# A change to a kernel

A Trainium2 kernel in raw Bass. Each change is traced through the code before it is run; then its result is given, and at the end why.

## The inputs

From the reference program:

~~~python
D_MODEL = 1024
BATCH = 1
SEQ = 128
DEPTH = 1
DEC_BATCH = 1
DEC_SEQ = 512
PAST_LEN = 128
GRID_W = 64
N_FOUR_GROUPS = 4
FOUR_GROUP = 128
FOUR_W = N_FOUR_GROUPS * FOUR_GROUP
N_HEADS = 4
HEAD_K = 128
HEAD_V = 128
HGRN_K_W = N_HEADS * HEAD_K
HGRN_V_W = N_HEADS * HEAD_V
D_FF = 2816
CHUNK = 32
N_MOD = 9
EPS = 1e-6
IN_COLS = FOUR_W + 3 * HGRN_K_W + 2 * HGRN_V_W + 2 * D_MODEL
kernel_name = "hybrid_fnet_hgrn2_macaron_diffusion_step"
_drawn_inputs = setup_inputs
def setup_inputs(seed: int = 0) -> dict:
    key = jax.random.key(seed)
    ks = jax.random.split(key, 17)
    n = jax.random.normal
    f32 = jnp.float32
    return {
        "x_prompt": n(ks[0], (BATCH, SEQ, D_MODEL), f32),
        "x_sample": n(ks[1], (DEC_BATCH, DEC_SEQ, D_MODEL), f32),
        "state_hgrn": 0.5 * n(ks[2], (DEC_BATCH, DEPTH, 2, N_HEADS, HEAD_K, HEAD_V), f32),
        "c": n(ks[3], (DEC_BATCH, D_MODEL), f32),
        "c_ctx": n(ks[4], (D_MODEL,), f32),
        "w_mod": 0.5 * D_MODEL ** -0.5 * n(ks[5], (DEPTH, D_MODEL, N_MOD * D_MODEL), f32),
        "b_mod": 0.01 * n(ks[6], (DEPTH, N_MOD * D_MODEL), f32),
        "norm_pre": 1.0 + 0.05 * n(ks[7], (DEPTH, 3, D_MODEL), f32),
        "norm_post": 1.0 + 0.05 * n(ks[8], (DEPTH, 3, D_MODEL), f32),
        "ffn_w_in": D_MODEL ** -0.5 * n(ks[9], (DEPTH, 2, D_MODEL, 2 * D_FF), f32),
        "ffn_w_out": D_FF ** -0.5 * n(ks[10], (DEPTH, 2, D_FF, D_MODEL), f32),
        "w_in": D_MODEL ** -0.5 * n(ks[11], (DEPTH, D_MODEL, IN_COLS), f32),
        "w_four": FOUR_W ** -0.5 * n(ks[12], (DEPTH, FOUR_W, D_MODEL), f32),
        "hgrn_gain": 1.0 + 0.05 * n(ks[13], (DEPTH, HGRN_V_W), f32),
        "w_hgrn": HGRN_V_W ** -0.5 * n(ks[14], (DEPTH, HGRN_V_W, D_MODEL), f32),
        "w_out": D_MODEL ** -0.5 * n(ks[15], (DEPTH, D_MODEL, D_MODEL), f32),
        "lb_logits": 0.5 * n(ks[16], (DEPTH + 1, 2, HGRN_K_W), f32),
    }
def setup_inputs(seed=0):
    import zlib
    import numpy as np
    out = dict(_drawn_inputs(seed))
    spreads = {}
    factors = {'state_hgrn': 8.0, 'norm_post': 3.451, 'hgrn_gain': 6.248}
    for name, (base, spread) in spreads.items():
        noise = np.random.default_rng([zlib.crc32(name.encode()), seed]).standard_normal(out[name].shape)
        drawn = base * np.exp(spread * noise) if base else spread * noise
        out[name] = __import__('jax').numpy.asarray(drawn.astype(out[name].dtype))
    for name, factor in factors.items():
        out[name] = (out[name] * factor).astype(out[name].dtype)
    return out
~~~

## The kernel

This version passes the check below. Parts that the changes do not touch are left out, as marked.

~~~python
import concourse.bass as bass
from concourse import mybir
P = 128
D = 1024
KT = D // P
# ... lines 6 to 11 stand in the diff
NH = 4
NMOD = 9
EPS = 1e-6
TB = T * 4
W_IN_GATES = 3072
fp32 = mybir.dt.float32
# ... lines 18 to 32 left out
MOD_LATE = NMOD * D // 512 - MOD_EARLY
# ... lines 34 to 38 left out
class Phase:
    def __init__(self, slabs, dmas, bodies, kinds):
        self.base, self.raw0, self.bodies, self.kinds = slabs, list(dmas), bodies, kinds
        self.per = len(kinds)
        self.raw_per = [16 * sum(k for n, k in enumerate(kinds) if n % 2 == s) for s in (0, 1)]
    def slab(self, body, pos):
        return body * self.per + (self.base + pos)
    def raw_need(self, body, pos):
        body, pos = body + pos // self.per, pos % self.per
        s = pos % 2
        within = 16 * sum(k for n, k in enumerate(self.kinds[:pos + 1]) if n % 2 == s)
# ... lines 50 to 58 left out
def hybrid_step_kernel(nc, x_prompt, x_sample, state_hgrn, c, c_ctx, w_mod, b_mod, norm_pre, norm_post,
                       ffn_w_in, ffn_w_out, w_in, w_four, hgrn_gain, w_hgrn, w_out, lb_logits,
                       t_const, t_dft, t_mask, y_prompt, y_sample, new_state):
    PLAN, NSLAB = plan()
    top = [(nc.sbuf_base + 31) // 32 * 32]
    def place(name, shape, dtype, at=None):
        size = mybir.dt.size(dtype)
        for n in shape[1:]:
            size *= n
        if at is None:
            at = top[0]
            top[0] = (at + size + 31) // 32 * 32
        return nc.alloc_sbuf_tensor_at(name, shape, dtype, offset=at)
    XT = place("XT", [P, KT, T], fp32)
# ... lines 73 to 75 left out
    Y = place("Y", [P, KT, T], fp32, at=h_at)
    mid_at = top[0]
    Mhi = place("Mhi", [P, FT, T], fp32r)
    Mlo = place("Mlo", [P, FT, T], fp32r)
    raw = [place(f"raw{s}", [P, KT, P], fp32) for s in (0, 1)]
    Whi = [place(f"Whi{s}", [P, KT, P], fp32r) for s in (0, 1)]
    Wlo = [place(f"Wlo{s}", [P, KT, P], fp32r) for s in (0, 1)]
# ... lines 83 to 97 stand in the diff
    xtok = place("xtok", [P, NCH, D], fp32, at=tile_at(0))
# ... lines 99 to 112 stand in the diff
    UT = [place(f"UT{g}", [P, NCH, P], fp32, at=tile_at(18 + 4 * g)) for g in range(NH)]
    VRI = [place(f"VRI{g}", [P, 2, T], fp32, at=tile_at(n)) for g, n in enumerate((32, 34, 37, 40))]
    DFTS = place("DFTS", [P, 512], fp32, at=tile_at(36))
    DFTL = [[place(f"DFTL{part}{a}", [P, 512], fp32, at=tile_at(16 + 8 * part + 4 * (a // 2) + a % 2))
             for a in range(4)] for part in range(2)]
    QD = place("QD", [P, 2, NH, T], fp32, at=tile_at(8))
    KD = place("KD", [P, 2, NH, T], fp32, at=tile_at(16))
    FD = place("FD", [P, 2, NH, T], fp32, at=tile_at(24))
    VT = place("VT", [P, NCH, 512], fp32, at=tile_at(32))
# ... lines 122 to 128 stand in the diff
    SO = place("SO", [P, 2, P], fp32, at=tile_at(40) + 8192)
    Ohi = place("Ohi", [P, NH, T], fp32r, at=tile_at(8))
    Olo = place("Olo", [P, NH, T], fp32r, at=tile_at(12))
    MGhi = place("MGhi", [P, KT, T], fp32r, at=tile_at(16))
    MGlo = place("MGlo", [P, KT, T], fp32r, at=tile_at(24))
    PP = [nc.alloc_psum_tensor(f"PP{n}", [P, 2, 512], fp32) for n in range(4)]
    def halves(n):
        return PP[n][:, :, 0:HALF]
    def flat(n):
        return PP[n][:, :, :].rearrange("p a b -> p (a b)")
    def two(ap):
        return ap.rearrange("p (a b) -> p a b", a=2)
    sems = {}
    def sem(name):
        if name not in sems:
            sems[name] = nc.alloc_semaphore(name)
        return sems[name]
# ... lines 146 to 149 left out
    def level_ap(tensor, hd, first, tokens, h):
        base = tensor[:, 0, hd, first:first + tokens]
# ... lines 152 to 159 left out
    def pair_of(hd, lev):
        return 2 + (hd + lev) % 2
# ... lines 162 to 164 left out
    def _(sp):
# ... lines 166 to 178 left out
        def load(ph, body, pos, parts, first=False):
            if not first:
                sp.wait_ge(lo_done, ph.slab(body, pos) - 1)
            for k0, kn, src in parts:
                sp.dma_start(raw[pos % 2][:, k0:k0 + kn, :], src).then_inc(raw_full[pos % 2], 16)
        def col(ap, start):
            return ap[:, :, bass.ds(start, P)]
        def ffn_in_pair(ph, w, j, first=False):
            load(ph, j, 0, [(0, KT, col(w, j * P))], first)
            load(ph, j, 1, [(0, KT, col(w, j * P + DFF))], first)
        def load_mod(i, s):
            sp.dma_start(modl[s][:, :, :], wm[:, :, bass.ds(i * 512, 512)]).then_inc(sem(f"modl_in{s}"), 16)
        def load_ffn_in(f):
            ph = PLAN[f"ffn{f}_in"]
            w = ffn_w_in[0, f].rearrange("(k p) n -> p k n", p=P)
            if f == 0:
                ffn_in_pair(ph, w, 0, first=True)
# ... lines 196 to 209 left out
        def load_ffn_out(f):
            ph = PLAN[f"ffn{f}_out"]
            w = ffn_w_out[0, f].rearrange("(k p) n -> p k n", p=P)
            with sp.Fori(0, ph.bodies) as j:
                for n2 in range(2):
                    for s, (k0, kn) in enumerate(OUT_SPLIT):
# ... lines 216 to 220 left out
        with sp.Fori(0, ph.bodies) as hp:
            for a in range(2):
                for n, first_col in enumerate(HEAD_COLS):
# ... lines 224 to 231 left out
        with sp.Fori(0, ph.bodies) as j:
            for n2 in range(2):
                at = j * 2 * P + n2 * P
                load(ph, j, 3 * n2, [(0, KT, col(wi, at + W_IN_GATES))])
                load(ph, j, 3 * n2 + 1, [(0, KT, col(wi, at + (W_IN_GATES + D)))])
# ... lines 237 to 252 left out
    def _(pool):
        def split_lo(first, count):
            with pool.Fori(0, count // 2) as j:
                for s in range(2):
                    pool.wait_ge(hi_done, j * 2 + (first + s + 1))
                    nc.gpsimd.tensor_tensor(Wlo[s][:, :, :], raw[s][:, :, :], Whi[s][:, :, :].bitcast(fp32),
                                            ALU.subtract).then_inc(lo_done, 1)
        def boundary(b):
            for n in POOL_TILES:
                pool.wait_ge(sem("y_scaled"), b * KT + n + 1)
                nc.gpsimd.tensor_tensor(XT[:, n, :], XT[:, n, :], BT[n % 6][:, :], ALU.add)\
                    .then_inc(sem("x_new_pool"), 1)
        first = 0
        for b, name in enumerate(("mix_heads", "ffn1_in", None)):
            until = PLAN[name].base + 2 if name else NSLAB
            split_lo(first, until - first)
            boundary(b)
            first = until
    @block.tensor
    def _(pe):
        mm = nc.tensor.matmul
        def slab(ph, body, pos, rhs, outs, k_total=KT, first_slab=True, last_slab=True):
# ... lines 275 to 277 left out
            last = None
            for k, ((hi, lo), out) in enumerate(zip(rhs, outs)):
# ... lines 280 to 282 left out
                for a, (w, x) in enumerate(((Whi[s], hi), (Whi[s], lo), (Wlo[s], hi))):
                    for half in range(2):
                        last = mm(PP[out][:, half, 0:HALF], w[:, k, :], x[:, half * HALF:(half + 1) * HALF],
                                  start=first_slab and seen == 0 and a == 0,
                                  stop=last_slab and seen == n - 1 and a == 2)
            last.then_inc(slab_done, 1)
        def first_slabs(ph, b):
            for s in range(2):
                pe.wait_ge(lo_done, ph.slab(0, s) + 1)
            for k in range(KT):
                pe.wait_ge(sem("h_ready"), b * KT + k + 1)
                hi, lo = h_tiles[k]
                for s in range(2):
                    for a, (w, x) in enumerate(((Whi[s], hi), (Whi[s], lo), (Wlo[s], hi))):
                        for half in range(2):
                            m = mm(PP[s][:, half, 0:HALF], w[:, k, :], x[:, half * HALF:(half + 1) * HALF],
                                   start=k == 0 and a == 0, stop=k == KT - 1 and a == 2)
# ... lines 300 to 310 stand in the diff
        pe.wait_ge(sem("const_in"), 16)
        pe.wait_ge(sem("rows_in"), 16 * 7)
        transpose(PP[2][:, 0, 0:120], rowsA[:, :]).then_inc(sem("vec_T"), 1)
        transpose(PP[2][:, 1, 0:36], rowsB[:, :]).then_inc(sem("vec_T"), 1)
        pe.wait_ge(sem("x_in"), 32)
        pe.wait_ge(sem("ones_set"), 2)
        def mod_slab(w, vec, first=False):
            for k in range(KT):
                q = k % 4
                m = mm(PP[3][32 * q:32 * q + 32, 0, :], vec(k), w[:, k, :], start=first and k < 4,
                       stop=k >= 4, skip_group_check=not first)
            m.then_inc(sem("mod_mm"), 1)
        def fold_mod(i, rows):
            pe.wait_ge(sem("modrow"), i + 1)
            for q in range(4):
                at = i * P + q * 32
                m = mm(PP[3][:, 1, at:at + 32], rows[:, q * P:(q + 1) * P], ident[:, P:P + 32],
                       start=True, stop=True)
            m.then_inc(sem("mod_fold"), 1)
        for n in range(KT):
            if n >= 2:
                pe.wait_ge(sem("x_sq"), n - 1)
            for ch in range(NCH):
                m = transpose(flat(n % 2)[:, ch * P:(ch + 1) * P], xtok[:, ch, n * P:(n + 1) * P])
# ... lines 335 to 348 stand in the diff
            def step(j, mod=None, first=False):
                if mod is not None:
                    jj, s = mod
                    pe.wait_ge(sem(f"modl_in{s}"), jj * 16 + 16)
                    pe.wait_ge(sem("sw_set"), j + 1)
                    mod_slab(modl[s], lambda k: SW[s][:, k, :], first)
                if first:
# ... lines 356 to 358 left out
                pe.wait_ge(sem("hid_ready"), j + (f * FT + 1))
                slab(ph, j, 1, h_tiles, [1] * KT)
            first_slabs(ph, 2 * f)
            if f == 0:
                pe.wait_ge(sem("modrow"), 1)
                step(0, (0, 0), first=True)
# ... lines 365 to 375 left out
        def ffn_out(f, y0):
            ph = PLAN[f"ffn{f}_out"]
            with pe.Fori(0, ph.bodies) as j:
                for n2 in range(2):
                    pe.wait_ge(sem("y_sq"), j * 2 + (y0 + n2 + 1))
                    for s, (k0, kn) in enumerate(OUT_SPLIT):
                        pe.wait_ge(sem("mid_lo"), f * FT + k0 + kn + 1)
                        slab(ph, j, 3 * n2 + s, [(Mhi[:, k, :], Mlo[:, k, :]) for k in range(k0, k0 + kn)],
# ... lines 384 to 390 stand in the diff
                    if n >= 2:
                        pe.wait_ge(sem("out_tile"), n - 1)
                    for ch in range(NCH):
                        m = transpose(flat(n % 2)[:, ch * P:(ch + 1) * P], XT[:, n, ch * P:(ch + 1) * P])
                    m.then_inc(sem("out_T"), 1)
# ... lines 396 to 402 stand in the diff
        heads, first = PLAN["mix_heads"], PLAN["mix_heads"].base
        def quarter(i, part):
            s = i % 2
            if part == 0:
                pe.wait_ge(lo_done, first + i + 1)
                pe.wait_ge(sem("t_free"), i + 1)
            for k in (2 * part, 2 * part + 1):
                hi, lo = h_tiles[k]
                for a, (w, x) in enumerate(((Whi[s], hi), (Whi[s], lo), (Wlo[s], hi))):
                    for half in range(2):
                        m = mm(PP[s][:, half, 0:HALF], w[:, k, :], x[:, half * HALF:(half + 1) * HALF],
# ... lines 414 to 416 left out
        def token_major(i):
            s = i % 2
            pe.wait_ge(sem("t_ready"), i + 1)
            for ch in range(NCH):
                m = transpose(flat(s)[:, ch * P:(ch + 1) * P], TT[s][:, ch * P:(ch + 1) * P])
            m.then_inc(sem("tok_T"), 1)
        def diagonal(hd):
            pe.wait_ge(sem("ks_ready"), hd + 1)
            if hd:
                pe.wait_ge(sem("o_std"), hd)
            for ch in range(NCH):
                cols = slice(ch * P, (ch + 1) * P)
                m = mm(flat(pair_of(hd, 0))[:, cols], KX[0][:, cols], QD[:, 0, hd, cols], start=True, stop=True)
            m.then_inc(sem("lev_mm"), 1)
        def level(hd, lev):
            pe.wait_ge(sem("kx_ready"), 7 * hd + lev)
            pe.wait_ge(sem("upd_done"), 8 * hd + lev)
            if lev == 1:
                if hd:
                    pe.wait_ge(sem("o_full"), hd)
# ... lines 437 to 440 left out
            for ch in range(NCH):
                m = mm(flat(pair_of(hd, lev))[:, ch * P:(ch + 1) * P], KX[lev % 2][:, ch * P:(ch + 1) * P],
                       level_ap(QD, hd, ch * P, P, 1 << (lev - 1)), start=True, stop=True)
            m.then_inc(sem("lev_mm"), 1)
        def keys_to_tokens(hd):
            pe.wait_ge(sem("upd_done"), 8 * hd + 8)
            pe.wait_ge(sem("at_done"), 7 * hd + 6)
            for e, (d, ch) in enumerate(KEYS):
                m = transpose(flat(pair_of(hd, 0))[:, e * P:(e + 1) * P], KD[:, d, hd, ch * P:(ch + 1) * P])
            m.then_inc(sem("kT"), 1)
        def key_values(hd):
            pe.wait_ge(sem("ktok"), hd + 1)
            pe.wait_ge(sem("t_free"), 5 * hd + 4 + 2)
            pe.wait_ge(sem("at_done"), 7 * hd + 7)
            for e, (d, ch) in enumerate(KEYS):
                m = mm(flat(pair_of(hd, 1))[:, e * P:(e + 1) * P], KTOK[:, e, :], VT[:, ch, hd * P:(hd + 1) * P],
                       start=True, stop=True)
            m.then_inc(sem("kv_mm"), 1)
        def outputs(hd):
            pe.wait_ge(sem("sv_done"), hd + 1)
            for ch in range(NCH):
                out = flat(pair_of(hd, 0))[:, ch * P:(ch + 1) * P]
                m = mm(out, VT[:, ch, hd * P:(hd + 1) * P], AT[:, ch * P:(ch + 1) * P], start=True, stop=ch == 0)
                if ch:
                    mm(out, SV[:, 0, ch - 1, :], QD[:, 1, hd, ch * P:(ch + 1) * P], start=False, stop=False)
                    m = mm(out, SV[:, 1, 4 - ch, :], QD[:, 0, hd, ch * P:(ch + 1) * P], start=False, stop=True)
# ... lines 467 to 473 stand in the diff
                if h or t >= 8:
                    quarter(5 * h + t // 4, t % 4)
                if h and t % 2 and t <= 11:
                    level(h - 1, (t + 3) // 2)
                if h and t == 12:
                    keys_to_tokens(h - 1)
                if h and t == 13:
                    key_values(h - 1)
                if h and t == 15:
# ... lines 483 to 488 stand in the diff
                    token_major(5 * h + 3)
                if h < NH and t == 19:
                    level(h, 1)
                if h == NH and t >= 5 and t % 4 == 1:
# ... lines 493 to 498 stand in the diff
        def pos_dft(g):
            if g >= 2:
                pe.wait_ge(sem("v_re"), g - 1)
                pe.wait_ge(sem("v_im"), g - 1)
            pr, bank = 2 * (g % 2), g % 2
            mm(PP[pr][:, 0, 0:P], UT[g][:, 0, :], DFTS[:, 256:384], start=True, stop=True)
            mm(PP[pr][:, 0, P:2 * P], UT[g][:, 0, :], DFTS[:, 384:512], start=True, stop=True)
            for part, out in ((0, PP[pr][:, 1, :]), (1, PP[1][:, bank, :])):
                for a in range(4):
                    m = mm(out, UT[g][:, 1 + a, :], DFTL[part][a][:, :], start=a == 0, stop=a == 3)
            m.then_inc(sem("v_ready"), 1)
        def ch_dft(g):
# ... lines 511 to 514 left out
            for half in range(2):
                cols = slice(half * HALF, (half + 1) * HALF)
                mm(PP[3][:, half, 0:HALF], DFTS[:, 0:P], VRI[g][:, 0, cols], start=True, stop=False)
                m = mm(PP[3][:, half, 0:HALF], DFTS[:, P:2 * P], VRI[g][:, 1, cols], start=False, stop=True)
# ... lines 519 to 529 left out
        with pe.Fori(0, ph.bodies) as j:
            for n2 in range(2):
# ... lines 532 to 536 left out
                pe.wait_ge(sem("o_done"), NH)
                pe.wait_ge(sem("branch_b"), j * 2 + (n2 + 1))
                slab(ph, j, 3 * n2 + 2, fh, [2] * NH + [3] * NH)
        pe.wait_ge(sem("mg_done"), KT + 1)
# ... lines 541 to 545 left out
                slab(ph, j, s, mg, [s] * KT)
        boundary(1, KT)
        ffn_in(1)
        ffn_out(1, 2 * KT)
        boundary(2, 2 * KT, last=True)
# ... lines 551 to 556 stand in the diff
        def slab_wait(ph, body, pos):
            act.wait_ge(slab_done, ph.slab(body, pos) + 1)
        act.wait_ge(sem("vec_T"), 2)
        act.wait_ge(sem("s2_zero"), 1)
        A(VA[:, :], PP[2][:, 0, 0:120], ACT.Copy).then_inc(sem("vec_evac"), 1)
        A(VB[:, :], PP[2][:, 1, 0:36], ACT.Copy).then_inc(sem("vec_evac"), 1)
        A(TT[2][:, 1:2], PP[2][:, 0, 0:1], ACT.Copy).then_inc(sem("gate_ready"), 1)
        A(TT[2][:, 2:3], PP[2][:, 0, 0:1], ACT.Copy).then_inc(sem("mid_hi"), 1)
        A(TT[2][:, 3:4], PP[2][:, 0, 0:1], ACT.Copy).then_inc(sem("ga_ready"), 1)
        A(TT[2][:, 4:5], PP[2][:, 0, 0:1], ACT.Copy).then_inc(sem("gb_ready"), 1)
        A(TT[2][:, 5:6], PP[2][:, 0, 0:1], ACT.Copy).then_inc(sem("y_sq"), 2)
# ... lines 568 to 574 stand in the diff
            if n >= 2:
# ... lines 576 to 582 stand in the diff
        mod_rows(MOD_EARLY, modrow)
        ph = PLAN["ffn0_in"]
        for s in range(2):
            act.wait_ge(raw_full[s], 16)
            A(Whi[s][:, :, :], raw[s][:, :, :], ACT.Copy).then_inc(hi_done, 1)
# ... lines 588 to 594 stand in the diff
                act.wait_ge(sem("h_scaled"), b * KT + n + 1)
                if n >= 3:
                    act.wait_ge(sem("h_ready"), b * KT + n - 2)
                for cond, t0, t1 in TOK:
                    m = A(BH[n % 3][:, t0:t1], BT[n % 3][:, t0:t1], ACT.Identity,
                          bias=MV[:, 3 * b * KT + n, cond:cond + 1], scale=Avec[:, b, n, cond:cond + 1])
                m.then_inc(sem("h_full"), 1)
            full(0)
            for n in range(KT):
                if n + 1 < KT:
                    full(n + 1)
                act.wait_ge(sem("h_full"), b * KT + n + 1)
# ... lines 607 to 613 stand in the diff
                    A(OUTB[:, :, n * P:(n + 1) * P], flat(n % 2)[:, 0:T].rearrange("p (a b) -> p a b", a=NCH),
                      ACT.Copy).then_inc(sem("out_tile"), 1)
                else:
                    act.wait_ge(*x_new_need(b, n))
                    if n >= 2:
                        act.wait_ge(sem("x_stat"), (b + 1) * KT + n - 1)
                    A(TT[n % 2][:, :], XT[:, n, :], ACT.Square).then_inc(sem("x_sq"), 1)
        def ffn_in(f):
            ph = PLAN[f"ffn{f}_in"]
            def step(j):
                slab_wait(ph, j, 0)
                act.wait_ge(sem("hid_ready"), j + (f * FT + 1))
                A(two(TT[0][:, :]), halves(0), ACT.Silu).then_inc(sem("gate_ready"), 1)
# ... lines 627 to 629 left out
                act.wait_ge(sem("hid_ready"), j + (f * FT + 2))
                A(Mhi[:, bass.ds(j, 1), :], TT[1][:, :].rearrange("p (a b) -> p a b", a=1), ACT.Copy)\
# ... lines 632 to 641 left out
        def evac_y(j, n2, y0):
            b = y0 // KT
            act.wait_ge(sem("acc_done"), j * 2 + (y0 + n2 + 1))
            n = j * 2 + n2
            A(two(TT[n2][:, :]), halves(n2), ACT.Square).then_inc(sem("y_square"), 1)
            for cond, half, c0, c1 in ((0, 0, 0, CTX), (1, 0, CTX, HALF), (1, 1, 0, HALF)):
                m = A(Y[:, bass.ds(n, 1), half * HALF + c0:half * HALF + c1], PP[n2][:, half:half + 1, c0:c1],
                      ACT.Copy, scale=Gvec[:, b, bass.ds(n, 1), cond])
            m.then_inc(sem("y_sq"), 1)
        def ffn_out(f, y0, last=False):
            ph = PLAN[f"ffn{f}_out"]
            bodies = ph.bodies - 1 if last else ph.bodies
            act.wait_ge(sem("mod_set"), 2)
# ... lines 655 to 660 left out
            if last:
# ... lines 662 to 674 left out
        def fourier_re(g):
            act.wait_ge(sem("v_ready"), g + 1)
            pr = 2 * (g % 2)
            A(VRI[g][:, :, 0:P], PP[pr][:, 0, 0:2 * P].rearrange("p (a b) -> p a b", a=2), ACT.Copy)
            A(VRI[g][:, 0, P:T], PP[pr][:, 1, :], ACT.Copy).then_inc(sem("v_re"), 1)
        def fourier_hi(g):
            act.wait_ge(sem("yf_ready"), g + 1)
            A(two(Yhi[:, g, :]), halves(3), ACT.Copy).then_inc(sem("yhi_done"), 1)
        heads = PLAN["mix_heads"]
        def evac_slab(i):
            s = i % 2
            act.wait_ge(slab_done, heads.base + i + 1)
            act.wait_ge(sem("t_free"), i + 1)
            func = ACT.Copy if i >= 5 * NH or i % 5 == 3 else ACT.Sigmoid
            A(two(TT[s][:, :]), halves(s), func).then_inc(sem("t_ready"), 1)
# ... lines 690 to 704 left out
        def token_keys(hd):
            act.wait_ge(sem("kT"), hd + 1)
            for bank in range(2):
                m = A(KTOK[:, 4 * bank:4 * bank + 4, :],
                      PP[pair_of(hd, 0)][:, bank, :].rearrange("p (a b) -> p a b", a=4), ACT.Copy)
            m.then_inc(sem("ktok"), 1)
        def context_states(hd):
            act.wait_ge(sem("kv_mm"), hd + 1)
            if hd:
                act.wait_ge(sem("state_out"), 32 * hd)
            pr = pair_of(hd, 1)
            A(SO[:, :, :], PP[pr][:, :, 0:P], ACT.Copy).then_inc(sem("so_ready"), 1)
            act.wait_ge(sem("so_ready"), hd + 1)
            for d in range(2):
# ... lines 719 to 732 stand in the diff
        load_states(0)
        for h in range(NH + 1):
            if h == NH - 1:
                act.wait_ge(sem("o_done"), 2)
                act.dma_start(DFTS[:, :], t_dft[:, 0:512]).then_inc(sem("dft_in"), 16)
# ... lines 738 to 761 left out
            if h < NH:
                act.wait_ge(sem("lev_mm"), 8 * h + 1)
                A(AT[:, :], flat(pair_of(h, 0))[:, 0:T], ACT.Copy).then_inc(sem("at_start"), 1)
# ... lines 765 to 769 left out
        act.wait_ge(sem("o_done"), NH)
# ... lines 771 to 776 left out
        with act.Fori(0, ph.bodies) as j:
            for n2 in range(2):
                slab_wait(ph, j, 3 * n2)
                act.wait_ge(sem("mg_ready"), j * 2 + (n2 + 1))
                A(two(TT[0][:, :]), halves(0), ACT.Sigmoid).then_inc(sem("ga_ready"), 1)
                split_hi(ph, j, 3 * n2)
                slab_wait(ph, j, 3 * n2 + 1)
                A(two(TT[1][:, :]), halves(1), ACT.Sigmoid).then_inc(sem("gb_ready"), 1)
# ... lines 785 to 787 left out
                act.wait_ge(sem("mg_ready"), j * 2 + (n2 + 2))
                A(MGhi[:, bass.ds(j * 2 + n2, 1), :], TT[2][:, :].rearrange("p (a b) -> p a b", a=1), ACT.Copy)\
# ... lines 790 to 799 left out
        ffn_out(1, 2 * KT, last=True)
        boundary(2, last=True)
    @block.vector
    def _(dve):
        V = nc.vector
        chain = [0]
        def link(ins):
            chain[0] += 1
            ins.then_inc(sem("dve_chain"), 1)
# ... lines 809 to 831 stand in the diff
                link(V.tensor_tensor(MV[:, t0:t0 + 4 * slabs, cond].rearrange("p (i q) -> p i q", q=4),
                                     sums[:, 0:slabs, :, cond],
                                     VA[:, t0:t0 + 4 * slabs].rearrange("p (i q) -> p i q", q=4), ALU.add))
        def gains(b, pre_part, post_part):
            for cond in range(2):
# ... lines 837 to 839 left out
                post = VA[:, 96 + b * KT:96 + (b + 1) * KT]
                if pre_part:
                    link(V.scalar_tensor_tensor(Avec[:, b, :, cond], sc, 1.0, pre, ALU.add, ALU.mult))
                if post_part:
                    link(V.scalar_tensor_tensor(Gvec[:, b, :, cond], gt, 1.0 if b == 1 else 0.5, post,
# ... lines 845 to 860 stand in the diff
                dve.wait_ge(sem("h_hi"), b * KT + n + 1)
                V.tensor_tensor(Hlo[:, n, :], BH[n % 3][:, :], Hhi[:, n, :].bitcast(fp32), ALU.subtract)\
                    .then_inc(sem("h_ready"), 1)
                if n + 3 < KT:
# ... lines 865 to 876 stand in the diff
                    scaled(n + 1)
                if n not in POOL_TILES:
                    dve.wait_ge(sem("y_scaled"), b * KT + n + 1)
                    V.tensor_tensor(XT[:, n, :], XT[:, n, :], BT[n % 6][:, :], ALU.add).then_inc(sem("x_new_dve"), 1)
        def ffn_in(f):
            ph = PLAN[f"ffn{f}_in"]
            def step(j):
# ... lines 884 to 886 left out
                dve.wait_ge(sem("mid_lo"), j + (f * FT + 1))
                V.tensor_tensor(two(TT[1][:, :]), two(TT[0][:, :]), halves(1), ALU.mult)\
                    .then_inc(sem("hid_ready"), 1)
                dve.wait_ge(sem("mid_hi"), j + (f * FT + 2))
                V.tensor_tensor(Mlo[:, bass.ds(j, 1), :], TT[1][:, :].rearrange("p (a b) -> p a b", a=1),
                                Mhi[:, bass.ds(j, 1), :].bitcast(fp32), ALU.subtract).then_inc(sem("mid_lo"), 1)
            if f == 0:
                def window(i, s):
                    V.tensor_copy(SW[s][:, :, :], S2[:, :, bass.ds(30 - 2 * i if isinstance(i, int) else i * -2 + 30, 32)])\
# ... lines 896 to 903 left out
                        dve.wait_ge(sem("mod_mm"), jj * 2 + (MOD_EARLY + s + 1))
                        window(jj * 2 + (s + 2), s)
                step(MOD_LATE)
                dve.wait_ge(sem("mod_fold"), 2)
                mod_vectors(P, 2 * KT, MOD_LATE)
# ... lines 909 to 915 stand in the diff
                with dve.Fori(0, FT) as j:
                    step(j)
        def acc(j, n2, y0):
            dve.wait_ge(sem("y_square"), j * 2 + (y0 + n2 + 1))
            dve.wait_ge(sem("acc_done"), j * 2 + (y0 + n2 + 2))
            V.tensor_tensor(TT[2][:, :], TT[2][:, :], TT[n2][:, :], ALU.add).then_inc(sem("acc_done"), 1)
        def ffn_out(f, y0, last=False):
            ph = PLAN[f"ffn{f}_out"]
            link(V.memset(TT[2][:, :], 0.0))
            bodies = ph.bodies - 1 if last else ph.bodies
# ... lines 926 to 928 left out
            if last:
# ... lines 930 to 936 left out
        def fourier_im(g):
            dve.wait_ge(sem("v_ready"), g + 1)
            V.tensor_copy(VRI[g][:, 1, P:T], PP[1][:, g % 2, :]).then_inc(sem("v_im"), 1)
        def fourier_lo(g):
            dve.wait_ge(sem("yhi_done"), g + 1)
            V.tensor_tensor(two(Ylo[:, g, :]), halves(3), two(Yhi[:, g, :]).bitcast(fp32), ALU.subtract)\
# ... lines 943 to 948 left out
        def totals(hd, array, h, side):
            ap = blocks(FD, hd, array, h, side)[:, :, 0:1]
            return ap.to_broadcast([P, T // (2 * h), h]) if h > 1 else ap
        def gated(i, dst):
            dve.wait_ge(sem("t_ready"), i + 1)
            V.tensor_tensor(two(dst), two(TT[i % 2][:, :]), halves(i % 2), ALU.mult).then_inc(sem("t_free"), 1)
        def gate_and_keys(i, d):
# ... lines 956 to 962 stand in the diff
            dve.wait_ge(sem("t_free"), i + 3)
        def token_copy(i, dst):
            dve.wait_ge(sem("tok_T"), i // 5 + 1 if i < 5 * NH else i - 4 * NH + 1)
            V.tensor_copy(dst, flat(i % 2)[:, 0:T].rearrange("p (a b) -> p a b", a=NCH)).then_inc(sem("t_free"), 1)
        def update(hd, lev):
# ... lines 968 to 970 left out
            V.tensor_tensor(blocks(KD, hd, 0, h, 0), blocks(KD, hd, 0, h, 0), totals(hd, 1, h, 1), ALU.mult)
            V.tensor_tensor(blocks(KD, hd, 1, h, 1), blocks(KD, hd, 1, h, 1), totals(hd, 0, h, 0), ALU.mult)
            V.tensor_tensor(blocks(QD, hd, 0, h, 0), blocks(QD, hd, 0, h, 0), totals(hd, 0, h, 1), ALU.mult)
            link(V.tensor_tensor(blocks(QD, hd, 1, h, 1), blocks(QD, hd, 1, h, 1), totals(hd, 1, h, 0), ALU.mult))
            tot = FD[:, :, hd, :].rearrange("p d (b c) -> p d b c", c=2 * h)
            V.tensor_tensor(tot[:, :, :, 0], tot[:, :, :, 0], tot[:, :, :, h], ALU.mult)\
# ... lines 977 to 981 left out
            V.copy_predicated(AT[:, :].rearrange("p (a b) -> p a b", a=NCH),
                              mask[:, lev - 1:lev, :].to_broadcast([P, NCH, P]),
                              flat(pair_of(hd, lev))[:, 0:T].rearrange("p (a b) -> p a b", a=NCH))\
                .then_inc(sem("at_done"), 1)
        def carry_states(hd):
            dve.wait_ge(sem("state_in"), 32 * (hd + 1))
            dve.wait_ge(sem("so_ready"), hd + 1)
            kv = flat(pair_of(hd, 1))
            for e in range(3):
                V.scalar_tensor_tensor(SV[:, 0, e + 1, :], SV[:, 0, e, :], FD[:, 1, hd, (e + 1) * P:(e + 1) * P + 1],
                                       kv[:, (e + 1) * P:(e + 2) * P], ALU.mult, ALU.add)
                m = V.scalar_tensor_tensor(SV[:, 1, e + 1, :], SV[:, 1, e, :],
                                           FD[:, 0, hd, (4 - e) * P:(4 - e) * P + 1],
                                           kv[:, (7 - e) * P:(8 - e) * P], ALU.mult, ALU.add)
                if e < 2:
# ... lines 997 to 1008 stand in the diff
                .then_inc(sem("o_done"), 1)
        for h in range(NH + 1):
            if h:
                update(h - 1, 1)
                gated(5 * h - 1, GT[:, h - 1, :])
# ... lines 1014 to 1019 left out
            if h == NH:
                token_copy(5 * NH, UT[0][:, :, :])
            if h:
                update(h - 1, 5)
            if h < NH:
                gate_and_keys(5 * h + 1, 0)
                link(V.tensor_tensor(QD[:, 1, h, :], QD[:, 0, h, :], FD[:, 1, h, :], ALU.mult))
            if h:
                update(h - 1, 6)
            if h == NH:
                token_copy(5 * NH + 1, UT[1][:, :, :])
            if h:
                update(h - 1, 7)
            if h < NH:
                gate_and_keys(5 * h + 2, 1)
                V.tensor_tensor(KX[0][:, :], KD[:, 0, h, :], KD[:, 1, h, :], ALU.add).then_inc(sem("ks_ready"), 1)
            if h:
                carry_states(h - 1)
# ... lines 1038 to 1043 stand in the diff
                V.tensor_tensor(QD[:, 0, h, :], QD[:, 0, h, :], FD[:, 0, h, :], ALU.mult).then_inc(sem("upd_done"), 1)
            if h:
# ... lines 1046 to 1052 stand in the diff
                fourier_lo(g - 1)
        fourier_lo(NH - 1)
        ph = PLAN["mix_merge"]
        with dve.Fori(0, ph.bodies) as j:
            for n2 in range(2):
                dve.wait_ge(slab_done, ph.slab(j, 3 * n2 + 2) + 1)
                dve.wait_ge(sem("gb_ready"), j * 2 + (n2 + 2))
                V.tensor_tensor(two(TT[0][:, :]), two(TT[0][:, :]), halves(2), ALU.mult).then_inc(sem("branch_a"), 1)
                V.tensor_tensor(two(TT[1][:, :]), two(TT[1][:, :]), halves(3), ALU.mult).then_inc(sem("branch_b"), 1)
                dve.wait_ge(sem("branch_a"), j * 2 + (n2 + 1))
                dve.wait_ge(sem("branch_b"), j * 2 + (n2 + 2))
                dve.wait_ge(sem("mg_done"), j * 2 + (n2 + 1))
                V.tensor_tensor(TT[2][:, :], TT[0][:, :], TT[1][:, :], ALU.add).then_inc(sem("mg_ready"), 1)
                dve.wait_ge(sem("mg_hi"), j * 2 + (n2 + 1))
                V.tensor_tensor(MGlo[:, bass.ds(j * 2 + n2, 1), :], TT[2][:, :].rearrange("p (a b) -> p a b", a=1),
                                MGhi[:, bass.ds(j * 2 + n2, 1), :].bitcast(fp32), ALU.subtract)\
                    .then_inc(sem("mg_done"), 1)
        ph = PLAN["mix_out"]
        dve.wait_ge(sem("mg_done"), KT + 1)
        link(V.memset(TT[2][:, :], 0.0))
# ... lines 1073 to 1079 left out
        ffn_out(1, 2 * KT, last=True)
# ... lines 1081 to 1100 left out
def kernel(**inputs):
# ... lines 1102 to 1111 left out
    for i, shape in enumerate(_OUTS):
# ... lines 1113 to 1116 left out
~~~

## The check

Each version is built for the chip and then run in the instruction-level simulator with its race detector on. The run must end, and the outputs must be finite and agree with the reference within bounds. A version can fail by a data race, a semaphore race, a deadlock, NaN or inf, wrong values, a read of memory that it has not written, or a refusal by the build. The simulator fills memory that was never written with NaN and refuses most reads of bytes that still belong to an earlier tile. The race detector takes semaphore waits and drains, with what follows from them, as order. Queue order serves between TensorE's matmuls and transposes, except in the row-tile case below; on another engine it does not order a compute instruction's write after an earlier compute instruction's read, whatever the distance. It also counts as data races, when nothing orders them, two engines on one PSUM bank and 32-partition quadrant, reads included; two matmuls from different row tiles of one tiling mode into one bank and quadrant; and two Pool instructions in which different Q7 cores both read or both write the same 16 partitions, the cores being counted from each operand's start partition. A wait on an engine's compute instruction covers its earlier compute instructions. Most reads of SBUF or PSUM bytes last written under another tensor's name are refused, padding included.

## Change 1, to the kernel above

~~~diff
--- before.py
+++ after.py
@@ -6,6 +6,7 @@
 CTX, LAT = 128, 512
 T = CTX + LAT
 HALF = T // 2
+QT = T // 4
 NCH = T // P
 DFF = 2816
 FT = DFF // P
@@ -83,15 +84,15 @@
     TT = [place(f"TT{s}", [P, T], fp32) for s in (0, 1, 2)]
     ident = place("ident", [P, P + 32], fp32)
     ones_d = place("ones_d", [P, P], fp32)
-    ones_h = place("ones_h", [P, P], fp32)
+    SEL = place("SEL", [P, 4, P], fp32)
+    RQ = place("RQ", [P, QT], fp32)
     VA = place("VA", [P, 120], fp32)
     VB = place("VB", [P, 36], fp32)
     MV = place("MV", [P, NMOD * KT, 2], fp32)
     Avec = place("Avec", [P, 3, KT, 2], fp32)
     Gvec = place("Gvec", [P, 3, KT, 2], fp32)
-    LB = place("LB", [P, 6, 8], fp32)
+    LB = place("LB", [P, 5, 8], fp32)
     mask = place("mask", [P, 7, P], u8)
-    S2 = place("S2", [P, KT, 62], fp32)
     assert top[0] <= nc.sbuf_usable_end, (top[0], nc.sbuf_usable_end)
     def tile_at(n):
         return mid_at + n * TB
@@ -99,14 +100,15 @@
     rowsA = place("rowsA", [120, P], fp32, at=tile_at(8))
     rowsB = place("rowsB", [36, P], fp32, at=tile_at(8) + 512)
     modrow = place("modrow", [P, 512], fp32, at=tile_at(9))
+    spare = place("spare", [P, 8], fp32, at=tile_at(10))
     modw = [place(f"modw{s}", [P, KT, 512], fp32, at=tile_at(11) + 16384 * s) for s in range(4)]
     late_at = [tile_at(MOD_LATE_FREE), tile_at(FT + MOD_LATE_FREE)]
     modl = [place(f"modl{s}", [P, KT, 512], fp32, at=late_at[s]) for s in (0, 1)]
     modrowl = place("modrowl", [P, 512], fp32, at=late_at[0] + 16384)
     SW = [place(f"SW{s}", [P, KT, 32], fp32, at=late_at[1] + 16384 + 1024 * s) for s in (0, 1)]
-    BT = [place(f"BT{s}", [P, T], fp32, at=tile_at(n)) for s, n in enumerate((37, 38, 39, 40, 42, 43))]
+    S2 = place("S2", [P, KT, 62], fp32, at=late_at[1] + 16384 + 2048)
+    BT = [place(f"BT{s}", [P, T], fp32, at=tile_at(n)) for s, n in enumerate((37, 38, 39, 40, 41, 42))]
     BH = BT[3:6]
-    RS = place("RS", [P, T], fp32, at=tile_at(41))
     OUTB = place("OUTB", [P, NCH, D], fp32, at=tile_at(0))
     Yhi = place("Yhi", [P, NH, T], fp32r, at=tile_at(0))
     Ylo = place("Ylo", [P, NH, T], fp32r, at=tile_at(4))
@@ -122,7 +124,8 @@
     GT = place("GT", [P, NH, T], fp32, at=tile_at(36))
     AT = place("AT", [P, T], fp32, at=tile_at(0))
     KX = [place(f"KX{n}", [P, T], fp32, at=tile_at(1 + n)) for n in range(2)]
-    OT = place("OT", [P, T], fp32, at=tile_at(3))
+    OSQ = place("OSQ", [P, T], fp32, at=tile_at(3))
+    OT = place("OT", [P, T], fp32, at=tile_at(7))
     maskf = place("maskf", [P, 7, P], fp32, at=tile_at(4))
     KTOK = place("KTOK", [P, 8, P], fp32, at=tile_at(40))
     SV = place("SV", [P, 2, 4, P], fp32, at=tile_at(40) + 4096)
@@ -300,11 +303,19 @@
                     if k == KT - 1:
                         m.then_inc(slab_done, 1)
         h_tiles = [(Hhi[:, k, :], Hlo[:, k, :]) for k in range(KT)]
-        def stat(src, n, out, one, first=True, last=True):
-            for half in range(2):
-                m = mm(PP[out][:, half, 0:HALF], one[:, :], src[:, half * HALF:(half + 1) * HALF],
+        def stat(src, pr, one, first=True, last=True):
+            for q in range(4):
+                m = mm(PP[pr][32 * q:32 * q + 32, 0, 0:QT], one[:, 0:32], src[:, q * QT:(q + 1) * QT],
                        start=first, stop=last)
             return m
+        def spread(pr):
+            for q in range(4):
+                at = q % 2 * QT
+                m = mm(PP[pr][:, q // 2, at:at + QT], SEL[:, q, :], RQ[:, :], start=True, stop=True)
+            return m
+        def spread_x(b):
+            pe.wait_ge(sem("x_rstd"), b + 1)
+            spread(2).then_inc(sem("x_spread"), 1)
         def transpose(out, in_):
             k = in_.shape[0]
             return nc.tensor.transpose(out, in_, ident[0:k, 0:k])
@@ -335,14 +346,15 @@
             m.then_inc(sem("x_T"), 1)
             if n >= 1:
                 pe.wait_ge(sem("x_sq"), n)
-                stat(TT[(n - 1) % 2], n - 1, 2, ones_d, n == 1, False).then_inc(sem("x_stat"), 1)
+                stat(TT[(n - 1) % 2], 2, ones_d, n == 1, False).then_inc(sem("x_stat"), 1)
             if n in MOD_AFTER:
                 i = MOD_AFTER.index(n)
                 pe.wait_ge(sem(f"modw_in{i}"), 16)
                 pe.wait_ge(sem("silu_c"), 2)
                 mod_slab(modw[i], lambda k: S2[:, k, 30 - 2 * i:62 - 2 * i], i == 0)
         pe.wait_ge(sem("x_sq"), KT)
-        stat(TT[(KT - 1) % 2], KT - 1, 2, ones_d, False, True).then_inc(sem("x_stat"), 1)
+        stat(TT[(KT - 1) % 2], 2, ones_d, False, True).then_inc(sem("x_stat"), 1)
+        spread_x(0)
         fold_mod(0, modrow)
         def ffn_in(f):
             ph = PLAN[f"ffn{f}_in"]
@@ -384,7 +396,9 @@
                              [n2] * kn, first_slab=s == 0, last_slab=s == 2)
         def boundary(b, y0, last=False):
             pe.wait_ge(sem("acc_done"), y0 + KT + 2)
-            stat(TT[2], 0, 2, ones_d).then_inc(sem("y_stat"), 1)
+            stat(TT[2], 3, ones_d).then_inc(sem("y_stat"), 1)
+            pe.wait_ge(sem("y_rstd"), b + 1)
+            spread(3).then_inc(sem("y_spread"), 1)
             if last:
                 for n in range(KT):
                     pe.wait_ge(*x_new_need(b, n))
@@ -396,7 +410,8 @@
                 return
             for n in range(KT):
                 pe.wait_ge(sem("x_sq"), (b + 1) * KT + n + 1)
-                stat(TT[n % 2], n, 3, ones_d, n == 0, n == KT - 1).then_inc(sem("x_stat"), 1)
+                stat(TT[n % 2], 2, ones_d, n == 0, n == KT - 1).then_inc(sem("x_stat"), 1)
+            spread_x(b + 1)
         ffn_in(0)
         ffn_out(0, 0)
         boundary(0, 0)
@@ -467,7 +482,10 @@
             m.then_inc(sem("o_mm"), 1)
         def output_stat(hd):
             pe.wait_ge(sem("o_sq"), hd + 1)
-            stat(OT, 0, pair_of(hd, 1), ones_h).then_inc(sem("o_stat"), 1)
+            stat(OSQ, pair_of(hd, 1), ones_d).then_inc(sem("o_stat"), 1)
+        def output_spread(hd):
+            pe.wait_ge(sem("o_rstd"), hd + 1)
+            spread(pair_of(hd, 0)).then_inc(sem("o_spread"), 1)
         first_slabs(heads, 1)
         for h in range(NH + 1):
             for t in range(20 if h < NH else 16):
@@ -483,6 +501,8 @@
                     outputs(h - 1)
                 if h and t == 16:
                     output_stat(h - 1)
+                if h and t == 17:
+                    output_spread(h - 1)
                 if h < NH and t == 17:
                     diagonal(h)
                 if h < NH and t == 18:
@@ -493,6 +513,7 @@
                     token_major(5 * NH + (t - 5) // 4)
         output_stat(NH - 1)
         token_major(5 * NH + 3)
+        output_spread(NH - 1)
         pe.wait_ge(sem("dft_in"), 16 * 9)
         pe.wait_ge(sem("t_free"), 24 + 2)
         pe.wait_ge(sem("o_full"), NH)
@@ -551,6 +572,8 @@
     @block.scalar
     def _(act):
         A = nc.scalar.activation
+        def rms(pr, features=D):
+            return A(RQ[:, :], PP[pr][:, 0, 0:QT], ACT.Sqrt, bias=EPS, scale=float(D // features))
         def split_hi(ph, body, pos):
             act.wait_ge(raw_full[pos % 2], ph.raw_need(body, pos + 2))
             A(Whi[pos % 2][:, :, :], raw[pos % 2][:, :, :], ACT.Copy).then_inc(hi_done, 1)
@@ -568,7 +591,7 @@
         A(S2[:, :, 30], PP[2][:, 1, 28:36], ACT.Silu).then_inc(sem("silu_c"), 1)
         A(S2[:, :, 31], PP[2][:, 1, 20:28], ACT.Silu).then_inc(sem("silu_c"), 1)
         act.wait_ge(sem("lb_max"), 1)
-        A(LB[:, 2:4, :], LB[:, 2:4, :], ACT.Exp).then_inc(sem("lb_exp"), 1)
+        A(LB[:, 1:3, :], LB[:, 1:3, :], ACT.Exp).then_inc(sem("lb_exp"), 1)
         for n in range(KT):
             act.wait_ge(sem("x_T"), n + 1)
             A(XT[:, n, :], flat(n % 2)[:, 0:T], ACT.Copy)
@@ -576,7 +599,7 @@
                 act.wait_ge(sem("x_stat"), n - 1)
             A(TT[n % 2][:, :], flat(n % 2)[:, 0:T], ACT.Square).then_inc(sem("x_sq"), 1)
         act.wait_ge(sem("x_stat"), KT)
-        A(two(RS[:, :]), halves(2), ACT.Sqrt, bias=EPS).then_inc(sem("x_std"), 1)
+        rms(2).then_inc(sem("x_std"), 1)
         def mod_rows(slabs, rows):
             act.wait_ge(sem("mod_mm"), slabs)
             A(rows[:, :], PP[3][:, 0, :], ACT.Copy).then_inc(sem("modrow"), 1)
@@ -588,7 +611,7 @@
         def make_h(b):
             if b:
                 act.wait_ge(sem("x_stat"), (b + 1) * KT)
-                A(two(RS[:, :]), halves(3), ACT.Sqrt, bias=EPS).then_inc(sem("x_std"), 1)
+                rms(2).then_inc(sem("x_std"), 1)
             else:
                 act.wait_ge(sem("mod_set"), 1)
             def full(n):
@@ -607,7 +630,7 @@
                 A(Hhi[:, n, :], BH[n % 3][:, :], ACT.Copy).then_inc(sem("h_hi"), 1)
         def boundary(b, last=False):
             act.wait_ge(sem("y_stat"), b + 1)
-            A(two(RS[:, :]), halves(2), ACT.Sqrt, bias=EPS).then_inc(sem("y_std"), 1)
+            rms(3).then_inc(sem("y_std"), 1)
             for n in range(KT):
                 if last:
                     act.wait_ge(sem("out_T"), n + 1)
@@ -719,14 +742,12 @@
                 act.dma_start(new_state[0, 0, d, hd], SO[:, d, :]).then_inc(sem("state_out"), 16)
         def output_square(hd):
             act.wait_ge(sem("o_mm"), hd + 1)
-            if hd:
-                act.wait_ge(sem("o_done"), hd)
-            A(OT[:, :], flat(pair_of(hd, 0))[:, 0:T], ACT.Square).then_inc(sem("o_sq"), 1)
+            A(OSQ[:, :], flat(pair_of(hd, 0))[:, 0:T], ACT.Square).then_inc(sem("o_sq"), 1)
             if hd + 1 < NH:
                 load_states(hd + 1)
         def output_std(hd):
             act.wait_ge(sem("o_stat"), hd + 1)
-            A(two(OT[:, :]), halves(pair_of(hd, 1)), ACT.Sqrt, bias=EPS).then_inc(sem("o_std"), 1)
+            rms(pair_of(hd, 1), P).then_inc(sem("o_std"), 1)
         def output_hi(hd):
             act.wait_ge(sem("o_full"), hd + 1)
             A(Ohi[:, hd, :], OT[:, :], ACT.Copy).then_inc(sem("o_hi"), 1)
@@ -809,23 +830,26 @@
             dve.wait_ge(sem("dve_chain"), chain[0])
         V.memset(S2[:, :, :], 0.0).then_inc(sem("s2_zero"), 1)
         V.memset(ones_d[:, :], 1.0 / D).then_inc(sem("ones_set"), 1)
-        V.memset(ones_h[:, :], 1.0 / P).then_inc(sem("ones_set"), 1)
-        V.memset(LB[:, 0, 1:2], 0.0).then_inc(sem("hid_ready"), 1)
-        V.memset(LB[:, 0, 6:7], 0.0).then_inc(sem("mid_lo"), 1)
-        V.memset(LB[:, 0, 7:8], 0.0).then_inc(sem("mg_done"), 1)
-        V.memset(LB[:, 0, 2:3], 0.0).then_inc(sem("mg_ready"), 1)
-        V.memset(LB[:, 0, 3:4], 0.0).then_inc(sem("branch_b"), 1)
-        V.memset(LB[:, 0, 4:5], 0.0).then_inc(sem("t_free"), 2)
-        V.memset(LB[:, 0, 5:6], 0.0).then_inc(sem("acc_done"), 2)
+        link(V.memset(SEL[:, :, :], 0.0))
+        for q in range(4):
+            m = V.memset(SEL[32 * q:32 * q + 32, q, :], 1.0 / 32)
+        m.then_inc(sem("ones_set"), 1)
+        V.memset(spare[:, 1:2], 0.0).then_inc(sem("hid_ready"), 1)
+        V.memset(spare[:, 6:7], 0.0).then_inc(sem("mid_lo"), 1)
+        V.memset(spare[:, 7:8], 0.0).then_inc(sem("mg_done"), 1)
+        V.memset(spare[:, 2:3], 0.0).then_inc(sem("mg_ready"), 1)
+        V.memset(spare[:, 3:4], 0.0).then_inc(sem("branch_b"), 1)
+        V.memset(spare[:, 4:5], 0.0).then_inc(sem("t_free"), 2)
+        V.memset(spare[:, 5:6], 0.0).then_inc(sem("acc_done"), 2)
         dve.wait_ge(sem("vec_evac"), 2)
-        link(V.tensor_tensor(LB[:, 1, :], VB[:, 4:12], VB[:, 12:20], ALU.max))
-        link(V.tensor_tensor(LB[:, 2, :], VB[:, 4:12], LB[:, 1, :], ALU.subtract))
-        V.tensor_tensor(LB[:, 3, :], VB[:, 12:20], LB[:, 1, :], ALU.subtract).then_inc(sem("lb_max"), 1)
+        link(V.tensor_tensor(LB[:, 0, :], VB[:, 4:12], VB[:, 12:20], ALU.max))
+        link(V.tensor_tensor(LB[:, 1, :], VB[:, 4:12], LB[:, 0, :], ALU.subtract))
+        V.tensor_tensor(LB[:, 2, :], VB[:, 12:20], LB[:, 0, :], ALU.subtract).then_inc(sem("lb_max"), 1)
         dve.wait_ge(sem("lb_exp"), 1)
-        link(V.tensor_tensor(LB[:, 1, :], LB[:, 2, :], LB[:, 3, :], ALU.add))
-        link(V.reciprocal(LB[:, 3, :], LB[:, 1, :]))
-        link(V.tensor_tensor(LB[:, 4, :], LB[:, 2, :], LB[:, 3, :], ALU.mult))
-        link(V.tensor_scalar(LB[:, 5, :], LB[:, 4, :], -1.0, 1.0, ALU.mult, ALU.add))
+        link(V.tensor_tensor(LB[:, 0, :], LB[:, 1, :], LB[:, 2, :], ALU.add))
+        link(V.reciprocal(LB[:, 2, :], LB[:, 0, :]))
+        link(V.tensor_tensor(LB[:, 3, :], LB[:, 1, :], LB[:, 2, :], ALU.mult))
+        link(V.tensor_scalar(LB[:, 4, :], LB[:, 3, :], -1.0, 1.0, ALU.mult, ALU.add))
         def mod_vectors(block_at, t0, slabs):
             for cond in range(2):
                 sums = PP[3][:, 1, block_at:block_at + P].rearrange("p (q i c) -> p i q c", q=4, c=2)
@@ -845,16 +869,17 @@
                                                 ALU.mult, ALU.mult))
         def make_h(b):
             dve.wait_ge(sem("x_std"), b + 1)
-            link(V.reciprocal(RS[:, :], RS[:, :]))
+            V.reciprocal(RQ[:, :], RQ[:, :]).then_inc(sem("x_rstd"), 1)
             if b == 0:
                 dve.wait_ge(sem("mod_fold"), 1)
                 mod_vectors(0, 0, MOD_EARLY)
                 gains(0, True, False)
-                V.memset(LB[:, 0, 0:1], 0.0).then_inc(sem("mod_set"), 1)
+                V.memset(spare[:, 0:1], 0.0).then_inc(sem("mod_set"), 1)
+            dve.wait_ge(sem("x_spread"), b + 1)
             def scaled(n):
                 if n >= 3:
                     dve.wait_ge(sem("h_full"), b * KT + n - 2)
-                V.tensor_tensor(BT[n % 3][:, :], XT[:, n, :], RS[:, :], ALU.mult).then_inc(sem("h_scaled"), 1)
+                V.tensor_tensor(two(BT[n % 3][:, :]), two(XT[:, n, :]), halves(2), ALU.mult).then_inc(sem("h_scaled"), 1)
             for n in range(3):
                 scaled(n)
             for n in range(KT):
@@ -865,12 +890,14 @@
                     scaled(n + 3)
         def boundary(b):
             dve.wait_ge(sem("y_std"), b + 1)
-            link(V.reciprocal(RS[:, :], RS[:, :]))
+            V.reciprocal(RQ[:, :], RQ[:, :]).then_inc(sem("y_rstd"), 1)
+            dve.wait_ge(sem("y_spread"), b + 1)
             dve.wait_ge(sem("y_sq"), (b + 1) * KT + 2)
             def scaled(n):
                 if n >= 6:
                     dve.wait_ge(*x_new_need(b, n - 6))
-                V.tensor_tensor(BT[n % 6][:, :], Y[:, n, :], RS[:, :], ALU.mult).then_inc(sem("y_scaled"), 1)
+                V.tensor_tensor(two(BT[n % 6][:, :]), two(Y[:, n, :]), halves(3), ALU.mult)\
+                    .then_inc(sem("y_scaled"), 1)
             scaled(0)
             for n in range(KT):
                 if n + 1 < KT:
@@ -909,7 +936,7 @@
                 gains(0, False, True)
                 gains(1, True, True)
                 gains(2, True, True)
-                V.memset(LB[:, 1, 0:1], 0.0).then_inc(sem("mod_set"), 1)
+                V.memset(LB[:, 0, 0:1], 0.0).then_inc(sem("mod_set"), 1)
                 with dve.Fori(MOD_LATE + 1, FT) as j:
                     step(j)
             else:
@@ -956,7 +983,7 @@
             hd = i // 5
             dve.wait_ge(sem("t_ready"), i + 1)
             at = d * NH + hd
-            link(V.tensor_scalar(FD[:, 1 - d, hd, :], TT[i % 2][:, :], LB[:, 5, at:at + 1], LB[:, 4, at:at + 1],
+            link(V.tensor_scalar(FD[:, 1 - d, hd, :], TT[i % 2][:, :], LB[:, 4, at:at + 1], LB[:, 3, at:at + 1],
                                  ALU.mult, ALU.add))
             V.tensor_scalar(KD[:, d, hd, :], FD[:, 1 - d, hd, :], -1.0, 1.0, ALU.mult, ALU.add)\
                 .then_inc(sem("t_free"), 1)
@@ -997,12 +1024,18 @@
                     link(m)
                 else:
                     m.then_inc(sem("sv_done"), 1)
+        def output_gated(hd):
+            dve.wait_ge(sem("o_sq"), hd + 1)
+            if hd:
+                dve.wait_ge(sem("o_done"), hd)
+            V.scalar_tensor_tensor(OT[:, :], flat(pair_of(hd, 0))[:, 0:T], VB[:, hd:hd + 1], GT[:, hd, :],
+                                   ALU.mult, ALU.mult).then_inc(sem("o_gated"), 1)
+            dve.wait_ge(sem("o_std"), hd + 1)
+            V.reciprocal(RQ[:, :], RQ[:, :]).then_inc(sem("o_rstd"), 1)
         def output_norm(hd):
-            dve.wait_ge(sem("o_std"), hd + 1)
-            link(V.reciprocal(OT[:, :], OT[:, :]))
-            link(V.tensor_tensor(OT[:, :], OT[:, :], flat(pair_of(hd, 0))[:, 0:T], ALU.mult))
-            V.scalar_tensor_tensor(OT[:, :], OT[:, :], VB[:, hd:hd + 1], GT[:, hd, :], ALU.mult, ALU.mult)\
-                .then_inc(sem("o_full"), 1)
+            dve.wait_ge(sem("o_spread"), hd + 1)
+            dve.wait_ge(sem("o_gated"), hd + 1)
+            V.tensor_tensor(two(OT[:, :]), two(OT[:, :]), halves(pair_of(hd, 0)), ALU.mult).then_inc(sem("o_full"), 1)
         def output_lo(hd):
             dve.wait_ge(sem("o_hi"), hd + 1)
             V.tensor_tensor(Olo[:, hd, :], OT[:, :], Ohi[:, hd, :].bitcast(fp32), ALU.subtract)\
@@ -1038,6 +1071,9 @@
             if h == NH:
                 token_copy(5 * NH + 2, UT[2][:, :, :])
             if h:
+                output_gated(h - 1)
+                if h == NH:
+                    token_copy(5 * NH + 3, UT[3][:, :, :])
                 output_norm(h - 1)
             if h < NH:
                 dve.wait_ge(sem("lev_mm"), 8 * h + 1)
@@ -1046,7 +1082,6 @@
                 output_lo(h - 1)
             if h < NH:
                 token_copy(5 * h + 3, VT[:, :, h * P:(h + 1) * P])
-        token_copy(5 * NH + 3, UT[3][:, :, :])
         for g in range(NH):
             fourier_im(g)
             if g >= 1:
~~~

### Trace

1. The hunks in order.
- Constants: `QT`=160.
- Placement: `ones_h` goes; `SEL` (2048 B), `RQ` (640 B) come; `LB` loses a row; `S2` moves behind `SW`; `spare` at tile 10; `BT[4]`, `BT[5]` move to tiles 41, 42; `RS` goes. `OSQ` takes tile 3, `OT` tile 7.
- PE: `stat` writes four quadrants of bank 0; `spread`, `spread_x`, `output_spread` are new. x statistics use PP[2], y statistics PP[3].
- ACT: `rms` writes `RQ`; the `LB` exp rows shift; `output_square` drops its `o_done` wait.
- DVE: `SEL` memsets, `LB` rows renumbered, reciprocals on `RQ`, PSUM multiplies, new `output_gated`, `token_copy(23)` earlier.

2. Arithmetic. `stat` gives quadrant q the sum over partitions of columns 160q to 160q+159, times 1/1024, repeated on 32 partitions. `rms` takes the root; for heads the scale is float(1024//128)=8, giving sum/128. `spread` with `SEL[:, q, :]` sums 32 equal reciprocals times 1/32, landing at bank q//2, column (q%2)*160: q=0 at 0, q=1 at 160, q=2 at bank 1 column 0, q=3 at bank 1 column 160. That is the layout of `halves`. Head output is raw times gain times gate times reciprocal, the old product reordered. Values agree.

3. Does a `first_mm` clear another group? In `stat` each q starts in its own 32-partition quadrant, and the Trainium skill's PSUM page makes the zero region bank × written quadrants. At n=0 four groups open, at middle n they accumulate, at n=7 they stop. `mod_slab` between them writes PP[3] only. In `spread` q=1 clears the bits of q=0, but nothing accumulates there and data stay. All contractions of `stat`, `spread` and `mod_slab` use 128 rows, so there are no different row tiles among them. N is 160.

4. `SEL` writes. The zero memset is linked, so its wait precedes the quadrant memsets at partitions 0, 32, 64, 96. The last increments `ones_set`, making 2 with `ones_d`; PE waits for 2. Every byte of `SEL` is written.

5. `RQ` life. ACT `rms` writes; DVE waits `x_std`/`y_std`/`o_std`, inverts, increments `*_rstd`; PE waits and reads. Could the next `rms` overwrite during the read? It waits for a later `y_stat`, `x_stat` or `o_stat`, which PE issues after the previous `spread`; a wait on that matmul covers earlier PE work. Closed in all three families, including heads to `boundary(1)`.

6. PP[2] for x. `spread_x(0)` waits `x_rstd`≥1, after ACT's read. DVE waits `x_spread`≥1 and reads `halves(2)` for n=0..7. Meanwhile PE uses PP[0], PP[1] and, in ffn0, PP[3]. The next PP[2] write for b=0 is the x statistic of `boundary(0)`, behind `x_sq` and long after `h_scaled`. For b=1 it is `diagonal(0)`, which waits `ks_ready`, a DVE instruction after `make_h`. No bank conflict appears.

7. PP[3] for y. `boundary(0)` comes after the folded modulation was consumed before `step(15)` on DVE. `spread(3)` follows `y_rstd`. DVE reads PP[3] while PE writes x statistics to PP[2]: different banks. In `boundary(1)` PP[3] was last read in `mix_merge`, before `mg_done`.

8. Head PSUM, hd=0: outputs in PP[2], statistic in PP[3]. ACT squares PP[2]; would DVE's `output_gated` read it at the same time? `dve.wait_ge(sem("o_sq"), hd + 1)` closes that. `spread` then overwrites PP[2] after `o_rstd`, which covers the DVE read and ACT's. `diagonal(1)` overwrites PP[3] after `o_std`≥1, that is after `rms`. `level(1, 1)` overwrites PP[2] after `o_full`≥1. hd=1 swaps banks. For hd=3, `pos_dft` follows `o_full`≥4.

9. `OSQ` and `OT`. `OSQ` is rewritten after `o_mm` hd+1, which PE issues after `output_stat(hd-1)`; this replaces the dropped wait. `OT` is rewritten after `o_done`≥hd, covering `output_hi` and `output_lo`. `output_norm` waits `o_gated`. Tile 7 is clear of `maskf` (tile 4, 3584 B) and `QD` (tile 8). `Ylo[:, 3]` later covers it, after `yhi_done`, with ACT past `o_done`≥4. `GT` read: linked instructions of `update` lie between `gated` and `output_gated`.

10. `S2` at a reused address. `MOD_LATE_FREE` is left out. Four `modw` buffers suggest `MOD_EARLY`=4 and `MOD_LATE`=14; with 14, `late_at[1]` is tile 36 = 92160 B. `modl[1]` ends at 108544, `SW` at 110592, `S2` at 112576, below the end of `Mlo` at 112640. `BT[5]` ends at 110080, `modw` at 93696, so neither touches `S2`. `Mlo[21]` (from 110080) is written only at step 21, long after the last window. The `BT` shift makes exactly this room.

11. Moved `BH`. `BH[1]` is now 104960–107520, inside `modl[1]`, and last read at n=7. Is the hidden wait before that load late enough? The old `BH[1]` was 107520–110080 and overlapped `modl[1]`'s last 1024 B, with the same n=7 reader, so a race-free base already had to wait for it. The same holds for `SW` and `load_states(0)`: old `SV[:, 1, 0, :]` at 108544 lay in the old `BH[1]`. `BH[2]` is last read at n=5, earlier. The placement of waits per DMA is not printed, which leaves small doubt.

12. `LB` and `spare`. Row 0 = max, rows 1 and 2 differences, exp on 1:3, row 0 = sum, row 2 = reciprocal, row 3 = share, row 4 = 1−row 3; `gate_and_keys` reads 4 and 3. Each reuse follows a link or `lb_exp`. `spare` is write-only, 32 B at tile 10, clear of `modrow` (ends 25088) and `modw` (starts 28160); `Mhi[:, 10]` is written after `mod_set` and `hid_ready` waits.

13. Deadlock, h=1. PE t=16: `output_stat(0)`; t=17: `output_spread(0)` waits `o_rstd`, which needs DVE past `carry_states(0)`, `o_sq`, `o_std`. None needs PE beyond t=16. `quarter(9, 0)` wants `t_free`≥10; slab 7 freed gives 10, before `output_gated`. `diagonal(1)` follows with `ks_ready` already given.

14. The end, h=4. PE: `output_stat(3)`, `token_major(23)`, `output_spread(3)`. DVE: `output_gated(3)`, `token_copy(23)` with `tok_T`≥8 (4 + 4 increments), then `output_norm(3)`. That order matches. ACT's `evac_slab(23)` must precede `output_hi(3)`; those lines are left out, so it stays open. Its own `t_free`≥24 is met by `token_copy(21)`. `UT[3]` at tile 30 is `FD[:, 1, 2, :]`, dead since head 2. `t_free` still ends at 26.

15. Operand legality and space. DVE multiplies have one PSUM input; all PSUM writes are TensorE's fp32. Fixed space grows by 2688−2528=160 B, small.

16. No fault follows from the printed lines. The riskiest access is PE's `spread` over the raw head outputs, closed by `pe.wait_ge(sem("o_rstd"), hd + 1)` behind both readers. Remaining doubt lies in the unprinted ACT order at h=4 and the DMA waits on reused tiles. The forecast is a pass.

Verdict before the run: it passes the check (chance of passing: 83 in 100).

### Result

The version passed the check.

## Why change 1 passed

A near version failed with a data race:

~~~text
PsumBankConflict: PSUM bank conflict (core 0): Activation READ(PP2) and the earlier DVE READ(PP2) both use PSUM bank 4, partitions 0-31, and nothing orders them: the earlier instruction is DVE instruction #223 and engine Activation is only synchronized with DVE instructions through #222.
[cut]
~~~

From that version to this one:

~~~diff
--- before.py
+++ after.py
@@ -1026,5 +1026,5 @@
                     m.then_inc(sem("sv_done"), 1)
         def output_gated(hd):
-            dve.wait_ge(sem("o_mm"), hd + 1)
+            dve.wait_ge(sem("o_sq"), hd + 1)
             if hd:
                 dve.wait_ge(sem("o_done"), hd)
~~~

The change is sound mainly where two engines read the raw head output in PSUM. `output_square(hd)` on ACT reads `flat(pair_of(hd, 0))`, and the new `output_gated(hd)` on DVE reads the same pair. The line that keeps them apart is `dve.wait_ge(sem("o_sq"), hd + 1)`: the square itself increments `o_sq`, so DVE starts only after ACT's read has ended.

The near version waited on `o_mm` instead. ACT waits on that same increment, so one matmul completion released both readers. The message reports Activation READ(PP2) and DVE READ(PP2) on bank 4 with nothing ordering them. It names no code lines; the likely pair is the square and the gated product of an even head, since `pair_of(hd, 0)` is 2 there.

The rule is in the check's text and in the Trainium skill's PSUM page: two engines on one bank and quadrant collide, reads included. In the kernel before the change, DVE read the raw head output only in `output_norm`, after `o_std`, which ACT increments after its square.

The later overwrite by `spread(pair_of(hd, 0))` waits for `o_rstd`. DVE gives it after its own read and after `o_std`, so both readers are covered.

On a chip. No chip run of this version is shown, and a pass in the simulator leaves that open.

The trace in hindsight. The forecast was right. Step 8 decided it: it asked whether DVE could read while ACT squares, and closed that with the exact line by which the near version differs. Recounted: growth 2848−2688=160 B, `S2` ends at 112576 below 112640, `t_free` reaches 24 after slab 21, and `tok_T` reaches 8.

Steps 7 and 10 guess `MOD_EARLY`=4 and `MOD_LATE`=14. Step 11 infers an unprinted wait from the earlier layout, and step 14 leaves ACT's order at h=4 open. The pass settles, for the simulator, that these places neither race nor deadlock; it does not confirm the guessed constants.

To carry over. When a change lets a second engine read a PSUM tile that another engine already reads, check that its wait is on the first reader's completion and not on the matmul that releases both, because two reads of one bank and quadrant also collide.
